# A change to a kernel

A Trainium2 kernel in Tile. Each change is traced through the code before it is run; then its result is given, and at the end why.

## The inputs

From the reference program:

~~~python
D_MODEL = 1024
BATCH = 1
SEQ = 2048
DEPTH = 1
PLE_DIM = 256
MLA_HEADS = 4
QK_NOPE_DIM = 128
QK_ROPE_DIM = 64
QK_HEAD_DIM = QK_NOPE_DIM + QK_ROPE_DIM
V_HEAD_DIM = 128
Q_LORA_RANK = 256
KV_LORA_RANK = 128
ROPE_THETA = 10000.0
MLA_WIDTH = MLA_HEADS * V_HEAD_DIM
Q_BLOCK = 128
MLSTM_HEADS = 4
MLSTM_HEAD_DIM = 128
MLSTM_WIDTH = MLSTM_HEADS * MLSTM_HEAD_DIM
CONV_WIDTH = 4
CHUNK = 64
D_MIX = MLA_WIDTH + MLSTM_WIDTH
IN_SIZES = (Q_LORA_RANK, KV_LORA_RANK, QK_ROPE_DIM, MLSTM_WIDTH, MLSTM_WIDTH, MLSTM_WIDTH, MLSTM_WIDTH, MLSTM_HEADS, MLSTM_HEADS)
D_IN = sum(IN_SIZES)
D_FF = ((8 * D_MODEL + 3 * 256 - 1) // (3 * 256)) * 256
EPS = 1e-6
kernel_name = "hymba_mla_mlstm_layer"
_drawn_inputs = setup_inputs
def setup_inputs(seed: int = 0) -> dict:
    key = jax.random.key(seed)
    ks = jax.random.split(key, 26)
    f32 = jnp.float32
    def nrm(k, shape, scale):
        return jax.random.normal(k, shape, f32) * scale
    def gain(k, shape):
        return 1.0 + 0.05 * jax.random.normal(k, shape, f32)
    L = DEPTH
    x = nrm(ks[0], (BATCH, SEQ, D_MODEL), 1.0)
    p = nrm(ks[1], (DEPTH, BATCH, SEQ, PLE_DIM), 1.0)
    offset = jax.random.randint(ks[2], (BATCH, 1), 0, 1024, dtype=jnp.int32)
    positions = (offset + jnp.arange(SEQ, dtype=jnp.int32)[None, :]).astype(jnp.int32)
    return {
        "x": x,
        "p": p,
        "positions": positions,
        "attn_pre_norm": gain(ks[3], (L, D_MODEL)),
        "attn_post_norm": gain(ks[4], (L, D_MODEL)),
        "w_in": nrm(ks[5], (L, D_MODEL, D_IN), D_MODEL ** -0.5),
        "q_norm": gain(ks[6], (L, Q_LORA_RANK)),
        "kv_norm": gain(ks[7], (L, KV_LORA_RANK)),
        "w_uq": nrm(ks[8], (L, Q_LORA_RANK, MLA_HEADS * QK_HEAD_DIM), Q_LORA_RANK ** -0.5),
        "w_ukv": nrm(ks[9], (L, KV_LORA_RANK, MLA_HEADS * (QK_NOPE_DIM + V_HEAD_DIM)), KV_LORA_RANK ** -0.5),
        "conv_w": nrm(ks[10], (L, CONV_WIDTH, 2 * MLSTM_WIDTH), CONV_WIDTH ** -0.5),
        "conv_b": nrm(ks[11], (L, 2 * MLSTM_WIDTH), 0.02),
        "gate_bias_i": nrm(ks[12], (L, MLSTM_HEADS), 0.1),
        "gate_bias_f": 3.0 + nrm(ks[13], (L, MLSTM_HEADS), 0.5),
        "mlstm_norm": gain(ks[14], (L, MLSTM_WIDTH)),
        "w_out": nrm(ks[15], (L, D_MIX, D_MODEL), D_MIX ** -0.5),
        "ffn_pre_norm": gain(ks[16], (L, D_MODEL)),
        "ffn_post_norm": gain(ks[17], (L, D_MODEL)),
        "w_gate": nrm(ks[18], (L, D_MODEL, D_FF), D_MODEL ** -0.5),
        "w_up": nrm(ks[19], (L, D_MODEL, D_FF), D_MODEL ** -0.5),
        "w_down": nrm(ks[20], (L, D_FF, D_MODEL), D_FF ** -0.5),
        "w_ple_proj": nrm(ks[21], (L, PLE_DIM, D_MODEL), PLE_DIM ** -0.5),
        "w_ple_gate": nrm(ks[22], (L, D_MODEL, D_MODEL), D_MODEL ** -0.5),
    }
def setup_inputs(seed=0):
    import zlib
    import numpy as np
    out = dict(_drawn_inputs(seed))
    spreads = {}
    factors = {'q_norm': 7.204,
     'kv_norm': 4.168,
     'conv_b': 28.607,
     'gate_bias_i': 200.0,
     'gate_bias_f': 30.832,
     'mlstm_norm': 8.0}
    for name, (base, spread) in spreads.items():
        noise = np.random.default_rng([zlib.crc32(name.encode()), seed]).standard_normal(out[name].shape)
        drawn = base * np.exp(spread * noise) if base else spread * noise
        out[name] = __import__('jax').numpy.asarray(drawn.astype(out[name].dtype))
    for name, factor in factors.items():
        out[name] = (out[name] * factor).astype(out[name].dtype)
    return out
~~~

## The kernel

This version passes the check below. Parts that the changes do not touch are left out, as marked.

~~~python
import math
from contextlib import ExitStack
import concourse.bass as bass
import concourse.tile as tile
from concourse import mybir
F32 = mybir.dt.float32
F32R = mybir.dt.float32r
I32 = mybir.dt.int32
AF = mybir.ActivationFunctionType
ALU = mybir.AluOpType
AX = mybir.AxisListType
PSUM = bass.MemoryType.PSUM
DRAM = bass.MemoryType.DRAM
P = 128
D = 1024
T = 2048
TB = 512
NB = T // TB
KD = D // P
# ... lines 20 to 22 left out
H = 4
# ... lines 24 to 29 left out
def two_pi_parts():
    import numpy as np
    from fractions import Fraction
    pi = Fraction("3.14159265358979323846264338327950288419716939937510582097494459")
    rest, parts = 2 * pi, []
    for _ in range(6):
        e = math.floor(math.log2(float(rest)))
        step = Fraction(2) ** (e - 10)
        part = (rest // step) * step
        parts.append(float(part))
        rest -= part
    return parts
# ... lines 42 to 48 stand in the diff
    def setup(self):
        nc, a = self.nc, self.a
        c = self.const = self.pool(self.ctx, "const")
        self.dram = self.pool(self.ctx, "dram", space=DRAM)
        def const(name, shape):
            t = c.tile(shape, F32, name=name)
            nc.scalar.dma_start(out=t, in_=a[name])
            return t
        self.vecs = const("vecs", [P, 48])
        self.ident = const("ident", [P, P])
        nc.vector.tensor_scalar(self.vecs[:, 8:10], self.vecs[:, 8:10], QK_SCALE, None, ALU.mult)
        self.convp = const("convp", [P, 40])
        self.ones = c.tile([P, P], F32, name="ones")
        nc.vector.memset(self.ones, 1.0)
        R = H * T // P
        self.cols = c.tile([P, 3, R], F32, name="g_cols")
        self.dec = c.tile([P, R], F32, name="g_dec")
        self.rmean = {}
        for n in (1024, 256, 128):
            self.rmean[n] = c.tile([P, 1], F32, name=f"rmean{n}")
# ... lines 69 to 75 stand in the diff
        self.so = [dt([H, P, 2 * TB], F32, name=f"so{i}") for i in range(2)]
        self.q_n = [dt([H, P, TB], F32, name=f"q_n{b}") for b in range(NB)]
        self.k_n = [dt([H, P, TB], F32, name=f"k_n{b}") for b in range(NB)]
        self.v_n = [dt([4, P, H * P], F32, name=f"v_n{b}") for b in range(NB)]
        self.q_r = [dt([2, P, TB], F32, name=f"q_r{b}") for b in range(NB)]
        self.k_r = [dt([64, TB], F32, name=f"k_r{b}") for b in range(NB)]
        self.mix = [dt([2 * H, P, TB], F32, name=f"mix{b}") for b in range(NB)]
        self.y1 = [dt([KD, P, TB], F32, name=f"y1_{b}") for b in range(NB)]
        self.h1 = [dt([KD, P, TB], F32, name=f"h1_{b}") for b in range(NB)]
# ... lines 85 to 91 stand in the diff
    def split(self, src, hi, lo, hi_eng="act", lo_eng="dve"):
        if hi_eng == "act":
            self.nc.scalar.copy(out=hi, in_=src)
        else:
            self.nc.vector.tensor_copy(out=hi, in_=src)
        self.tt(lo_eng, lo, src, hi.bitcast(F32), ALU.subtract)
    def mm3(self, out, w, x, start, stop):
        mm = self.nc.tensor.matmul
        mm(out, w[0], x[0], start=start, stop=False)
        mm(out, w[0], x[1], start=False, stop=False)
        mm(out, w[1], x[0], start=False, stop=stop)
    def rsqrt(self, pool, name, m, shape):
        v = self.nc.vector
        y = pool.tile(shape, F32, name=name + "_y", bufs=2)
        b = pool.tile(shape, F32, name=name + "_b", bufs=2)
        v.tensor_scalar(y.bitcast(I32), m.bitcast(I32), -0.5, MAGIC_RSQRT, ALU.mult, ALU.add)
        for _ in range(3):
            v.tensor_tensor(b, y, y, ALU.mult)
            v.scalar_tensor_tensor(b, b, -0.5, m, ALU.mult, ALU.mult)
            v.scalar_tensor_tensor(y, b, 1.5, y, ALU.add, ALU.mult)
        return y
    def rms_begin(self, pool, acc, n, name="nrm"):
        nc = self.nc
        st = self.aux()
        for j in range(4):
            nc.tensor.matmul(st[:, j:j + 1], acc[:, j * P:(j + 1) * P], self.rmean[n], start=True, stop=True)
# ... lines 118 to 142 stand in the diff
        return self.psx.tile([P, TB], F32, name="psx")
    def square_sum(self, acc, src, first, eng="pool"):
        nc, g = self.nc, self.g
        if first:
            nc.scalar.activation(out=acc, in_=src, func=AF.Square)
            return
        sq = g.tile([P, TB], F32, name="sq", bufs=self.sq_bufs)
        nc.scalar.activation(out=sq, in_=src, func=AF.Square)
        self.tt(eng, acc, acc, sq, ALU.add)
    def acc_tile(self):
        return self.g.tile([P, TB], F32, name="acc", bufs=self.acc_bufs)
    def load(self, src):
        t = self.g.tile([P, TB], F32, name="ld", bufs=self.ld_bufs)
        self.nc.sync.dma_start(out=t, in_=src)
        return t
    def x_pair(self, src, lo_eng="dve"):
        g = self.g
        hi = g.tile([P, TB], F32R, name="xh", bufs=28)
        lo = g.tile([P, TB], F32R, name="xl", bufs=28)
        self.split(src, hi, lo, "act", lo_eng)
        return hi, lo
    def w_pair(self, src, n=TB, lo_eng="dve"):
        g = self.g
        hi = g.tile([P, TB], F32R, name="wh", bufs=self.w_bufs)
        lo = g.tile([P, TB], F32R, name="wl", bufs=self.w_bufs)
        self.split(src[:, :n], hi[:, :n], lo[:, :n], "act", lo_eng)
        return hi, lo
    def w_load(self, src, n=TB):
        t = self.g.tile([P, TB], F32, name="wr", bufs=self.wr_bufs)
        self.nc.sync.dma_start(out=t[:, :n], in_=src)
        return t
    def x_ops(self, get):
        g, tt = self.g, self.tt
        ops = [[] for _ in range(7)]
# ... lines 177 to 184 stand in the diff
            ops[1].append(self.x_pair(t2, "pool"))
            ops[2].append(self.x_pair(b21, "pool"))
            tt("dve", b12, b22, b12, ALU.subtract)
            ops[3].append(self.x_pair(b12, "dve"))
            ops[4].append(self.x_pair(t1, "pool"))
            tt("dve", b21, t2, b21, ALU.subtract)
            ops[5].append(self.x_pair(b21, "dve"))
            ops[6].append(self.x_pair(b22, "pool"))
        return ops
    def w_ops(self, w1, w2):
        g, tt = self.g, self.tt
# ... lines 196 to 202 stand in the diff
        tt("dve", s2, s1, a11, ALU.subtract)
        o1 = self.w_pair(s2)
        o2 = self.w_pair(a12, lo_eng="pool")
        tt("pool", a21, a11, a21, ALU.subtract)
        o3 = self.w_pair(a21)
        o4 = self.w_pair(s1)
        o5 = self.w_pair(a22, lo_eng="pool")
        tt("dve", a12, a12, s2, ALU.subtract)
        o6 = self.w_pair(a12)
        return [o0, o1, o2, o3, o4, o5, o6]
    def strassen(self, xo, pairs, emit):
        nc, g, tt = self.nc, self.g, self.tt
        def ct():
            return g.tile([P, TB], F32, name="ct", bufs=self.ct_bufs)
        def prod(ps, w, x, kk, start, stop):
            s = slice(kk * P, (kk + 1) * P)
            self.mm3(ps, (w[0][:, s], w[1][:, s]), x[kk], start, stop)
        n = len(pairs)
        for j, (w1, w2) in enumerate(pairs):
            wo = self.w_ops(w1, w2)
            ps = [self.bank() for _ in range(7)]
            if j in (0, n - 1):
# ... lines 225 to 237 stand in the diff
            c1, u2, c2, u3, c5, c22 = (ct() for _ in range(6))
            nc.scalar.copy(out=c1, in_=p1)
            tt("dve", u2, p6, c1, ALU.add)
            nc.scalar.copy(out=c2, in_=p2)
            tt("pool", c1, c2, c1, ALU.add)
            emit(j, 0, 0, c1)
            tt("dve", u3, p7, u2, ALU.add)
            nc.scalar.copy(out=c5, in_=p5)
            tt("dve", c22, p5, u3, ALU.add)
            emit(j, 1, 1, c22)
            tt("dve", u3, u3, p4, ALU.subtract)
            emit(j, 1, 0, u3)
            tt("pool", u2, c5, u2, ALU.add)
            tt("dve", u2, p3, u2, ALU.add)
            emit(j, 0, 1, u2)
    def phase1(self):
        nc, a, V = self.nc, self.a, self.vecs
        st = ExitStack()
        with st:
            g = self.g = self.pool(st, "inp")
# ... lines 258 to 334 stand in the diff
                rot = []
                for i in range(2):
                    ps = self.bank()
                    for k in range(2):
# ... lines 339 to 345 stand in the diff
                    cs, sn = self.angles(b)
                    for z, (x, y, op) in enumerate(((0, 1, ALU.subtract), (1, 0, ALU.add))):
                        t1 = g.tile([P, TB], F32, name="ct", bufs=self.ct_bufs)
                        t2 = g.tile([P, TB], F32, name="ct", bufs=self.ct_bufs)
                        nc.vector.tensor_tensor(t1, rot[x], cs, ALU.mult)
                        nc.vector.tensor_tensor(t2, rot[y], sn, ALU.mult)
                        nc.gpsimd.tensor_tensor(t1, t1, t2, op)
                        nc.sync.dma_start(out=self.q_r[b][z], in_=t1)
                    self.rope_key(b, cs, sn)
    def angles(self, b):
        out = []
        for z in range(2):
            t = self.g.tile([P, TB], F32, name="ld", bufs=self.ld_bufs)
            for j in range(4):
                self.nc.sync.dma_start(out=t[32 * j:32 * j + 32, :], in_=self.cs[z, 32 * b:32 * b + 32, :])
            out.append(t)
        return out
    def rope_key(self, b, cs, sn):
        nc = self.nc
        tok = slice(b * TB, (b + 1) * TB)
        kc, ks = (self.g.tile([P, TB], F32, name="ld", bufs=self.ld_bufs) for _ in range(2))
        nc.sync.dma_start(out=kc[0:64], in_=self.kg[0:64, tok])
        nc.sync.dma_start(out=ks[0:32], in_=self.kg[32:64, tok])
        nc.sync.dma_start(out=ks[32:64], in_=self.kg[0:32, tok])
        nc.vector.tensor_tensor(kc[0:64], kc[0:64], cs[0:64], ALU.mult)
        nc.gpsimd.tensor_tensor(ks[0:64], ks[0:64], sn[0:64], ALU.mult)
# ... lines 372 to 410 stand in the diff
                    raws[i] = [g.tile([P, T2 + 3], F32, name="raw", bufs=2), 0]
                    raw = raws[i][0]
                    if tb == 0:
                        nc.gpsimd.memset(raw[:, 0:3], 0.0)
                    else:
                        nc.gpsimd.tensor_copy(out=raw[:, 0:3], in_=halo[:, i, :])
                raw = raws[i][0]
                nc.scalar.copy(out=raw[:, 3 + t * TB:3 + (t + 1) * TB], in_=c)
                raws[i][1] += 1
                if raws[i][1] == 2:
                    nc.gpsimd.tensor_copy(out=new_halo[:, i, :], in_=raw[:, T2:T2 + 3])
                    cw = self.convp[:, 5 * i:5 * i + 5]
                    for o in (0, TB):
                        cv = g.tile([P, TB], F32, name="cv", bufs=1)
                        nc.scalar.activation(out=cv, in_=raw[:, o:o + TB], func=AF.Identity,
                                             scale=cw[:, 0:1], bias=cw[:, 4:5])
                        for k in range(1, 4):
                            nc.vector.scalar_tensor_tensor(cv, raw[:, o + k:o + k + TB], cw[:, k:k + 1], cv,
                                                           ALU.mult, ALU.add)
                        nc.scalar.activation(out=cv, in_=cv, func=AF.Silu)
                        nc.sync.dma_start(out=self.qk[tb][i, :, o:o + TB], in_=cv)
            elif i < 16:
                nc.sync.dma_start(out=self.vT[tb][i - 12, :, t * TB:(t + 1) * TB], in_=c)
            else:
                h = i - 16
                nc.scalar.activation(out=c, in_=c, func=AF.Sigmoid)
                nc.gpsimd.tensor_tensor(c, c, V[:, 11 + h:12 + h].broadcast_to([P, TB]), ALU.mult)
# ... lines 438 to 487 stand in the diff
        with st:
            mp = self.mp = self.pool(st, "mlstm")
            self.psM = self.pool(st, "psM", bufs=2, space=PSUM)
            self.psO = self.pool(st, "psO", bufs=1, space=PSUM)
            self.psS = self.pool(st, "psS", bufs=3, space=PSUM)
            self.psT = self.pool(st, "psT", bufs=2, space=PSUM)
            self.Cst = mp.tile([P, H, 130], F32, name="Cst", bufs=2)
            nc.vector.memset(self.Cst, 0.0)
            self.mask2 = mp.tile([P, P], F32, name="mask2")
            nc.sync.dma_start(out=self.mask2, in_=a["mask_sl"])
            self.vaug = []
            for i in range(3):
                t = mp.tile([P, H, 130], F32, name=f"vaug{i}")
                nc.gpsimd.memset(t[:, :, 128:130], 1.0)
                self.vaug.append(t)
            self.attention(st)
    def gates(self):
# ... lines 505 to 507 left out
        R = H * NC
        def g(name, shape=(R, P)):
            return gp.tile(list(shape), F32, name="g_" + name, bufs=1)
        rows = []
        for _ in range(2):
            x = gp.tile([P, 4, P], F32, name="ct", bufs=self.ct_bufs)
# ... lines 514 to 516 left out
        self.rd = self.dram.tile([2, R, P], F32, name="g_rd")
        i16, f16 = rows[0:2]
        nc.sync.dma_start(out=i16, in_=self.kg[64:68].rearrange("h (c l) -> (h c) l", l=P))
        nc.sync.dma_start(out=f16, in_=self.kg[68:72].rearrange("h (c l) -> (h c) l", l=P))
        v.tensor_scalar(i16, i16, gb[:, 0:1], None, ALU.add)
        v.tensor_scalar(f16, f16, gb[:, 1:2], None, ALU.add)
        t, e = rows[2:4]
        v.scalar_tensor_tensor(t, f16, -1.0, f16, ALU.mult, ALU.max)
        act(out=e, in_=t, func=AF.Exp, scale=-1.0)
# ... lines 526 to 566 left out
    def mlstm(self, gi):
# ... lines 568 to 572 left out
        def bank():
            return self.psM.tile([P, TB], F32, name="ps_m")
# ... lines 575 to 582 left out
        for cc in range(2):
            c = 2 * gi + cc
            cs = slice(cc * P, (cc + 1) * P)
# ... lines 586 to 611 left out
            for hh in range(2):
                hs = (2 * hh, 2 * hh + 1)
                kv = bank().rearrange("p (a x) -> p a x", a=2)
# ... lines 615 to 642 left out
        for cc in range(2):
            cs = slice(cc * P, (cc + 1) * P)
# ... lines 645 to 649 left out
    def attention(self, st):
# ... lines 651 to 664 left out
        for h in range(H):
            self.kn, self.vn = [], []
            for qb in range(NB):
                self.kn.append(self.fetch(self.k_n[qb][h], "kn", 6))
                self.vn.append(self.fetch(self.v_n[qb][:, :, h * P:(h + 1) * P].rearrange("t p d -> p t d"), "vn", 6))
                if h == 0:
                    raw = ap.tile([P, TB], F32, name="araw", bufs=3)
                    for z in range(2):
                        nc.sync.dma_start(out=raw[64 * z:64 * z + 64], in_=self.k_r[qb])
                    hi, lo = (ap.tile([P, TB], F32R, name=f"kr{s}_{qb}") for s in range(2))
# ... lines 675 to 679 left out
    def fetch(self, src, name, bufs):
        ap = self.ap
        raw = ap.tile([P, TB], F32, name="araw", bufs=3)
# ... lines 683 to 686 left out
        hi = ap.tile([P, TB], F32R, name=name + "h", bufs=bufs)
        lo = ap.tile([P, TB], F32R, name=name + "l", bufs=bufs)
        self.split(raw, hi, lo, "act", "pool")
        return hi, lo
    def attend(self, h, qb):
# ... lines 692 to 695 left out
        raw = ap.tile([P, TB], F32, name="araw", bufs=3)
# ... lines 697 to 699 left out
        nc.scalar.copy(out=qr, in_=raw)
# ... lines 701 to 705 left out
        for j in range(4):
            qs = slice(j * P, (j + 1) * P)
            for c in range(nch):
                diag = c == qb
# ... lines 710 to 730 left out
        else:
            rs = ap.tile([P, 4], F32, name="rs", bufs=2)
# ... lines 733 to 739 left out
            v.tensor_tensor(fac, fac, rs.unsqueeze(2).broadcast_to([P, 4, nch]), ALU.mult)
        for c in range(nch):
            for j in range(4):
# ... lines 743 to 746 left out
                else:
                    nc.gpsimd.tensor_tensor(sl, sl, fac[:, j, c:c + 1].broadcast_to([P, w]), ALU.mult)
        o_ps = self.psO.tile([P, TB], F32, name="ps_o")
        nkt = 4 * qb + 4
        for kt in range(nkt):
            j0 = max(0, kt - 4 * qb)
            t_ps = self.psT.tile([P, TB], F32, name="ps_t")
            kc = slice((kt % 4) * P, (kt % 4 + 1) * P)
            for j in range(j0, 4):
                nc.tensor.transpose(t_ps[:, j * P:(j + 1) * P], pt[j, kt // 4][:, kc], self.ident)
            c0 = j0 * P
# ... lines 758 to 760 left out
            else:
                th = ap.tile([P, TB], F32R, name="pth", bufs=3)
                tl = ap.tile([P, TB], F32R, name="ptl", bufs=3)
                ph, pl = th[:, c0:], tl[:, c0:]
                a0, b0 = c0, 0
            nc.scalar.copy(out=ph[:, b0:], in_=t_ps[:, c0:])
            v.tensor_tensor(pl[:, b0:], t_ps[:, c0:], ph[:, b0:].bitcast(F32), ALU.subtract)
            vk = (vn[kt // 4][0][:, kc], vn[kt // 4][1][:, kc])
            self.mm3(o_ps[:, a0:], vk, (ph, pl), kt == 0, kt == nkt - 1)
        o = ap.tile([P, TB], F32, name="ao", bufs=2)
        nc.scalar.copy(out=o, in_=o_ps)
        nc.sync.dma_start(out=self.mix[qb][h], in_=o)
    def phase3(self):
        nc, a, V = self.nc, self.a, self.vecs
        st = ExitStack()
        with st:
            g = self.g = self.pool(st, "ffn")
# ... lines 778 to 784 stand in the diff
                for t in range(2):
                    accs[2 * tb + t] = self.acc_tile()
                seen = set()
                def emit(j, n, t, c):
                    b = 2 * tb + t
                    nc.sync.dma_start(out=dst[b][2 * j + n], in_=c)
                    self.square_sum(accs[b], c, b not in seen)
                    seen.add(b)
                self.strassen(xo, [(w[2 * j], w[2 * j + 1]) for j in range(nt // 2)], emit)
            acc1 = {}
            def first_norm(b, r):
                acc = self.acc_tile()
                for n in range(KD):
                    y = self.load(self.y1[b][n])
                    x = self.load(a["xT"][n, :, b * TB:(b + 1) * TB])
                    nc.vector.scalar_tensor_tensor(y, y, V[:, 16 + n:17 + n], r, ALU.mult, ALU.mult)
                    nc.vector.tensor_tensor(y, y, x, ALU.add)
                    nc.sync.dma_start(out=self.h1[b][n], in_=y)
                    self.square_sum(acc, y, n == 0)
                if b < 2:
                    self.later.append(lambda: rf.__setitem__(b, self.rms_begin(g, acc, 1024, f"rf{b}")))
                else:
                    self.rms_later(acc, 1024, lambda r: make_f(b, r))
            def make_f(b, r):
                for n in range(KD):
                    x = self.load(self.h1[b][n])
                    nc.vector.scalar_tensor_tensor(x, x, V[:, 24 + n:25 + n], r, ALU.mult, ALU.mult)
                    nc.sync.dma_start(out=self.f[b][n], in_=x)
                f_done.append(b)
            for tb in range(2):
                xo = self.x_ops(lambda k, t: self.load(self.mix[2 * tb + t][k]))
                linear(xo, a["w_out"], KD, tb, self.y1, acc1)
                for b in (2 * tb, 2 * tb + 1):
                    self.rms_later(acc1[b], 1024, lambda r, b=b: first_norm(b, r))
            for tb in range(2):
                def get(k, t):
                    b = 2 * tb + t
                    x = self.load(self.h1[b][k])
                    nc.vector.scalar_tensor_tensor(x, x, V[:, 24 + k:25 + k], r[t], ALU.mult, ALU.mult)
                    return x
# ... lines 825 to 833 left out
            for b in range(NB):
                xs = [self.x_pair(self.load(self.hf[b][k]), "pool" if k % 3 == 0 else "dve") for k in range(KF)]
                acc = self.acc_tile()
                for n in range(KD):
                    ps = self.bank()
# ... lines 839 to 847 left out
                    y = g.tile([P, TB], F32, name="ct", bufs=self.ct_bufs)
# ... lines 849 to 856 left out
    def second_norm(self, b, r):
        nc, V = self.nc, self.vecs
# ... lines 859 to 878 left out
    def embed(self, tb, xo):
        nc, a, g = self.nc, self.a, self.g
        pp = []
        for t in range(2):
            for k in range(2):
                x = self.load(a["pT"][k, :, (2 * tb + t) * TB:(2 * tb + t + 1) * TB])
                hi = g.tile([P, TB], F32R, name="acc", bufs=self.acc_bufs)
                lo = g.tile([P, TB], F32R, name="ppl", bufs=4)
# ... lines 887 to 889 left out
        def emit(j, n, t, c):
# ... lines 891 to 896 left out
            ps = self.aux()
# ... lines 898 to 904 left out
            else:
                hi, lo = xo[0][i] if i < 4 else xo[6 if t else 2][i - 4]
# ... lines 907 to 918 left out
def layout(inp):
# ... lines 920 to 931 left out
    kg = np.zeros((D, P), np.float32)
# ... lines 933 to 935 left out
    a["w_in"] = f(tiles(np.concatenate([w[:, 0:384], kg, mq, mk, mv, mo], axis=1)))
# ... lines 937 to 939 left out
    a["w_uq"] = f(tiles(np.concatenate(cols, axis=1)).transpose(1, 0, 2).reshape(P, 1536))
# ... lines 941 to 948 left out
    vecs = np.zeros((P, 48), np.float32)
# ... lines 950 to 958 left out
    a["ropec"] = f(np.tile(inv, 4)[:, None])
# ... lines 960 to 980 left out
~~~

## The check

Each version is built for the chip and then run in the instruction-level simulator with its race detector on. The run must end, and the outputs must be finite and agree with the reference within bounds. A version can fail by a data race, a semaphore race, a deadlock, NaN or inf, wrong values, a read of memory that it has not written, or a refusal by the build. The simulator fills memory that was never written with NaN and refuses most reads of bytes that still belong to an earlier tile. Tile gives a tile its slot at its first write; tiles of one tag take their slots in the order in which the code first writes them, while other ready work may be reordered; a deadlock over slots is found when the kernel is built.

## Change 1, to the kernel above

~~~diff
--- before.py
+++ after.py
@@ -42,7 +42,7 @@
 class Layer:
     def __init__(self, ctx, tc, a):
         self.ctx, self.tc, self.nc, self.a = ctx, tc, tc.nc, a
-        self.later = []
+        self.later, self.side = [], []
     def pool(self, stack, name, bufs=1, space=None):
         kw = {} if space is None else {"space": space}
         return stack.enter_context(self.tc.tile_pool(name=name, bufs=bufs, **kw))
@@ -69,7 +69,6 @@
             nc.vector.memset(self.rmean[n], 1.0 / n)
         dt = self.dram.tile
         self.lat_raw = [dt([3, P, TB], F32, name=f"lat_raw{b}") for b in range(NB)]
-        self.lat = [dt([3, P, TB], F32, name=f"lat{b}") for b in range(NB)]
         self.kg = dt([72, T], F32, name="kg")
         self.qk = [dt([8, P, 2 * TB], F32, name=f"qk{i}") for i in range(2)]
         self.vT = [dt([H, P, 2 * TB], F32, name=f"vT{i}") for i in range(2)]
@@ -85,7 +84,6 @@
         self.hf = [dt([KF, P, TB], F32, name=f"hf{b}") for b in range(NB)]
         self.y2 = [dt([KD, P, TB], F32, name=f"y2_{b}") for b in range(NB)]
         self.f = [dt([KD, P, TB], F32, name=f"f{b}") for b in range(NB)]
-        self.u = [dt([KD, P, TB], F32, name=f"u{b}") for b in range(2)]
         self.h2 = [dt([KD, P, TB], F32, name=f"h2_{b}") for b in range(NB)]
     def tt(self, eng, out, x, y, op):
         (self.nc.gpsimd if eng == "pool" else self.nc.vector).tensor_tensor(out=out, in0=x, in1=y, op=op)
@@ -118,25 +116,35 @@
         m = pool.tile([P, 4], F32, name=name + "_m", bufs=2)
         nc.vector.tensor_scalar(m, st[:, 0:4], EPS, None, ALU.add)
         return self.rsqrt(pool, name, m, [P, 4])
-    def rms_end(self, pool, y):
+    def rms_diag(self, pool, y):
+        dg = pool.tile([P, 4, P], F32, name="tt", bufs=self.tt_bufs)
+        self.nc.vector.tensor_tensor(dg, self.ident.unsqueeze(1).broadcast_to([P, 4, P]),
+                                     y.unsqueeze(2).broadcast_to([P, 4, P]), ALU.mult)
+        return dg
+    def rms_end(self, pool, y, dg=None):
         nc = self.nc
+        if dg is None:
+            dg = self.rms_diag(pool, y)
         rb = self.aux()
-        for j in range(4):
-            dg = pool.tile([P, P], F32, name="nrm_dg", bufs=1)
-            nc.vector.tensor_scalar(dg, self.ident, y[:, j:j + 1], None, ALU.mult)
-            nc.tensor.matmul(rb[:, j * P:(j + 1) * P], self.ones, dg, start=True, stop=True)
+        nc.tensor.matmul(rb, self.ones, dg.rearrange("p a b -> p (a b)"), start=True, stop=True)
         r = pool.tile([P, TB], F32, name="nrm_r", bufs=2)
         nc.scalar.copy(out=r, in_=rb)
         return r
     def rms_later(self, acc, n, then):
         def begin():
             y = self.rms_begin(self.g, acc, n)
-            self.later.append(lambda: then(self.rms_end(self.g, y)))
+            def diag():
+                dg = self.rms_diag(self.g, y)
+                self.later.append(lambda: then(self.rms_end(self.g, y, dg)))
+            self.later.append(diag)
         self.later.append(begin)
     def run_later(self):
         todo, self.later = self.later, []
         for f in todo:
             f()
+    def tick(self):
+        if self.side:
+            self.side.pop(0)()
     def bank(self):
         return self.ps.tile([P, TB], F32, name="ps")
     def aux(self):
@@ -177,8 +185,8 @@
         for kk in range(4):
             b11, b12 = get(kk, 0), get(kk, 1)
             b21, b22 = get(4 + kk, 0), get(4 + kk, 1)
-            t1 = g.tile([P, TB], F32, name="tt", bufs=2)
-            t2 = g.tile([P, TB], F32, name="tt", bufs=2)
+            t1 = g.tile([P, TB], F32, name="tt", bufs=self.tt_bufs)
+            t2 = g.tile([P, TB], F32, name="tt", bufs=self.tt_bufs)
             ops[0].append(self.x_pair(b11, "pool"))
             tt("dve", t1, b12, b11, ALU.subtract)
             tt("dve", t2, b22, t1, ALU.subtract)
@@ -196,7 +204,7 @@
         a11, a12 = self.w_load(w1[:, 0:512]), self.w_load(w1[:, 512:1024])
         a21, a22 = self.w_load(w2[:, 0:512]), self.w_load(w2[:, 512:1024])
         def tmp():
-            return g.tile([P, TB], F32, name="st", bufs=2)
+            return g.tile([P, TB], F32, name="tt", bufs=self.tt_bufs)
         s1, s2 = tmp(), tmp()
         tt("pool", s1, a21, a22, ALU.add)
         o0 = self.w_pair(a11, lo_eng="pool")
@@ -225,13 +233,16 @@
                 for kk in range(4):
                     for i in range(7):
                         prod(ps[i], wo[i], xo[i], kk, kk == 0, kk == 3)
-                    if kk == 1:
+                        if i in (2, 5):
+                            self.tick()
+                    if kk in (0, 2):
                         self.run_later()
             else:
                 for i in range(7):
                     for kk in range(4):
                         prod(ps[i], wo[i], xo[i], kk, kk == 0, kk == 3)
-                    if i == 3:
+                    self.tick()
+                    if i in (1, 3, 5):
                         self.run_later()
             self.run_later()
             p1, p6, p2, p7, p5, p4, p3 = ps
@@ -258,77 +269,154 @@
             self.ps = self.pool(st, "ps", bufs=7, space=PSUM)
             self.psx = self.pool(st, "psx", bufs=1, space=PSUM)
             self.ld_bufs, self.w_bufs, self.ct_bufs = 5, 7, 8
-            self.wr_bufs, self.acc_bufs, self.sq_bufs = 5, 2, 1
-            halo = None
-            rs, xo = {}, {}
-            def x_src(k, b):
-                return a["xT"][k, :, b * TB:(b + 1) * TB]
-            def stats(t, get):
-                acc = self.acc_tile()
-                for k in range(KD):
-                    self.square_sum(acc, get(k, t), k == 0, "pool" if k % 2 else "dve")
-                return acc
-            def next_u(t, r):
-                for k in range(KD):
-                    x = self.load(x_src(k, 2 + t))
-                    nc.vector.scalar_tensor_tensor(x, x, V[:, k:k + 1], r, ALU.mult, ALU.mult)
-                    nc.sync.dma_start(out=self.u[t][k], in_=x)
-            def next_stats(t):
-                acc = stats(t, lambda k, t: self.load(x_src(k, 2 + t)))
-                self.rms_later(acc, 1024, lambda r: next_u(t, r))
+            self.wr_bufs, self.acc_bufs, self.sq_bufs, self.tt_bufs = 5, 2, 1, 3
+            self.acc_l, self.y_l = {}, {}
+            x0, rs = self.lead()
             def ops(get):
                 def unit(k, t):
                     x = get(k, t)
                     nc.vector.scalar_tensor_tensor(x, x, V[:, k:k + 1], rs[t], ALU.mult, ALU.mult)
                     return x
                 return self.x_ops(unit)
-            self.rope_tables()
-            first = {}
-            def keep(k, t):
-                if (k, t) not in first:
-                    if k == 7:
-                        x = g.tile([P, TB], F32, name="ld", bufs=self.ld_bufs)
+            def next_x(k, t):
+                return self.load(a["xT"][k, :, (2 + t) * TB:(3 + t) * TB])
+            ys = {}
+            def next_stats():
+                for t in range(2):
+                    acc = self.acc_tile()
+                    for k in range(KD):
+                        self.square_sum(acc, next_x(k, t), k == 0, "pool" if k % 2 else "dve")
+                        yield
+                    self.later.append(lambda t=t, acc=acc: ys.__setitem__(t, self.rms_begin(g, acc, 1024, "ys")))
+            self.side = list(self.rope_steps())
+            halo = self.project(0, ops(lambda k, t: x0[k, t]), None, next_stats())
+            while 1 not in ys:
+                self.run_later()
+            rs = [self.rms_end(g, ys[t]) for t in range(2)]
+            self.queries(0)
+            xo = ops(next_x)
+            self.project(1, xo, halo, None)
+            self.queries(1)
+    def lead(self):
+        nc, a, g, V = self.nc, self.a, self.g, self.vecs
+        w, n = {}, 4
+        def weight(i, o):
+            raw = self.w_load(a["w_in"][i][:, o * 512:(o + 1) * 512])
+            if (i, o) == (3, 1):
+                hi, lo = (g.tile([P, TB], F32R, name="ct", bufs=self.ct_bufs) for _ in range(2))
+                self.split(raw, hi, lo, "act", "pool")
+                return hi, lo
+            return self.w_pair(raw, lo_eng="pool" if i % 2 else "dve")
+        x0, rs = {}, {}
+        for t in range(2):
+            ps = [self.bank() for _ in range(n)]
+            acc = self.acc_tile()
+            for k in range(KD):
+                if k % 4 == 0:
+                    x = g.tile([P, TB], F32, name="ld", bufs=self.ld_bufs)
+                else:
+                    x = g.tile([P, TB], F32, name="xh" if k % 4 < 3 and (k != 6) else "xl", bufs=28)
+                nc.sync.dma_start(out=x, in_=a["xT"][k, :, t * TB:(t + 1) * TB])
+                x0[k, t] = x
+                hi = g.tile([P, TB], F32R, name="xh", bufs=28)
+                lo = g.tile([P, TB], F32R, name="xl", bufs=28)
+                nc.scalar.activation(out=hi, in_=x, func=AF.Copy, scale=V[:, k:k + 1])
+                nc.vector.scalar_tensor_tensor(lo, x, V[:, k:k + 1], hi.bitcast(F32), ALU.mult, ALU.subtract)
+                for i in range(n):
+                    if t == 0 and k % 4 == 0:
+                        w[i, k // 4] = weight(i, k // 4)
+                    s = slice(k % 4 * P, (k % 4 + 1) * P)
+                    wi = w[i, k // 4]
+                    self.mm3(ps[i], (wi[0][:, s], wi[1][:, s]), (hi, lo), k == 0, k == KD - 1)
+                self.square_sum(acc, x, k == 0, "pool")
+            rs[t] = self.rms_end(g, self.rms_begin(g, acc, 1024))
+            for i in (2, 3, 0, 1):
+                c = g.tile([P, TB], F32, name="ct", bufs=self.ct_bufs)
+                nc.vector.tensor_tensor(c, ps[i], rs[t], ALU.mult)
+                self.latent(0, i, t, c)
+        return x0, rs
+    def latent(self, tb, i, t, c):
+        nc = self.nc
+        b = 2 * tb + t
+        if i == 3:
+            nc.sync.dma_start(out=self.kg[:, b * TB:(b + 1) * TB], in_=c[:72])
+            return
+        nc.sync.dma_start(out=self.lat_raw[b][i], in_=c)
+        kind = "kv" if i == 2 else "q"
+        first = (b, kind) not in self.acc_l
+        if first:
+            self.acc_l[b, kind] = self.acc_tile()
+        acc = self.acc_l[b, kind]
+        self.square_sum(acc, c, first)
+        if i == 2 or not first:
+            def begin():
+                self.y_l[b, kind] = self.rms_begin(self.g, acc, 128 if i == 2 else 256, "y" + kind)
+            self.later.append(begin)
+    def put(self, ps, dst, shape=None):
+        c = self.g.tile([P, TB], F32, name="ct", bufs=self.ct_bufs)
+        self.nc.scalar.copy(out=c, in_=ps)
+        self.nc.sync.dma_start(out=dst, in_=c if shape is None else c.rearrange("p (j d) -> p j d", j=shape))
+    def keys_values(self, tb):
+        nc, a, g, V = self.nc, self.a, self.g, self.vecs
+        st = {}
+        def normalise(t):
+            b = 2 * tb + t
+            if t == 0:
+                for z in range(2):
+                    st[z] = g.tile([P, 2 * TB + 3], F32R, name="raw", bufs=2)
+            x = self.load(self.lat_raw[b][2])
+            r = self.rms_end(g, self.y_l[b, "kv"])
+            nc.vector.scalar_tensor_tensor(x, x, V[:, 10:11], r, ALU.mult, ALU.mult)
+            s = slice(t * TB, (t + 1) * TB)
+            self.split(x, st[0][:, s], st[1][:, s], "act", "pool")
+        def weight(c0):
+            raw = self.w_load(a["w_ukv"][:, c0:c0 + 256], 256)
+            hi, lo = (g.tile([P, 256], F32R, name="wu" + z, bufs=1) for z in "hl")
+            self.split(raw[:, :256], hi, lo, "act", "pool")
+            st["w", c0] = hi, lo
+        def k_step(hh, i, t):
+            w = st["w", hh * 256]
+            s, x = slice(i * P, (i + 1) * P), slice(t * TB, (t + 1) * TB)
+            ps = self.aux()
+            self.mm3(ps, (w[0][:, s], w[1][:, s]), (st[0][:, x], st[1][:, x]), True, True)
+            self.put(ps, self.k_n[2 * tb + t][2 * hh + i])
+        def v_step(hh, t, jj):
+            w = st["w", 512 + hh * 256]
+            ps = self.aux()
+            for j in range(2):
+                s = slice(t * TB + (2 * jj + j) * P, t * TB + (2 * jj + j + 1) * P)
+                self.mm3(ps[:, j * 256:(j + 1) * 256], (st[0][:, s], st[1][:, s]), w, True, True)
+            dst = self.v_n[2 * tb + t][2 * jj:2 * jj + 2, :, hh * 256:(hh + 1) * 256]
+            self.put(ps, dst.rearrange("j p d -> p j d"), 2)
+        steps = [lambda: normalise(0), lambda: normalise(1)]
+        order = [c for hh in range(2) for c in (hh * 256, 512 + hh * 256)]
+        for n, c0 in enumerate(order):
+            new = []
+            hh = (c0 % 512) // 256
+            for x in range(2):
+                for y in range(2):
+                    if c0 < 512:
+                        new.append(lambda hh=hh, x=x, y=y: k_step(hh, x, y))
                     else:
-                        x = g.tile([P, TB], F32, name="xh" if k % 4 < 2 else "xl", bufs=28)
-                    nc.sync.dma_start(out=x, in_=x_src(k, t))
-                    first[k, t] = x
-                return first[k, t]
-            for k in (0, 4, 1, 5, 2, 6, 3, 7):
-                for t in range(2):
-                    keep(k, t)
-            for t in range(2):
-                rs[t] = self.rms_end(g, self.rms_begin(g, stats(t, keep), 1024))
-            xo = ops(keep)
-            halo = self.project(0, xo, None, next_stats)
-            self.up_proj(0)
-            xo = self.x_ops(lambda k, t: self.load(self.u[t][k]))
-            self.project(1, xo, halo, None)
-            self.up_proj(1)
-    def up_proj(self, tb):
-        nc, a, g = self.nc, self.a, self.g
-        lat = [[self.x_pair(self.load(self.lat[2 * tb + t][i]), "pool") for i in range(3)] for t in range(2)]
-        def put(ps, dst):
-            c = g.tile([P, TB], F32, name="ct", bufs=self.ct_bufs)
-            nc.scalar.copy(out=c, in_=ps)
-            nc.sync.dma_start(out=dst, in_=c)
-        def weight(name, c0):
-            return self.w_pair(self.w_load(a[name][:, c0:c0 + 512]), lo_eng="pool")
-        wk, wv = weight("w_ukv", 0), weight("w_ukv", 512)
+                        new.append(lambda hh=hh, x=x, y=y: v_step(hh, x, y))
+            at = len(steps) - (1 if n == 0 else 3)
+            old = steps[at]
+            steps[at] = lambda old=old, c0=c0: (old(), weight(c0))
+            steps += new
+        return steps
+    def queries(self, tb):
+        nc, a, g, V = self.nc, self.a, self.g, self.vecs
+        lat = []
         for t in range(2):
             b = 2 * tb + t
-            ckv = lat[t][2]
-            for h in range(H):
-                ps = self.bank()
-                s = slice(h * P, (h + 1) * P)
-                self.mm3(ps, (wk[0][:, s], wk[1][:, s]), ckv, True, True)
-                put(ps, self.k_n[b][h])
-            for j in range(4):
-                ps = self.bank()
-                s = slice(j * P, (j + 1) * P)
-                self.mm3(ps, (ckv[0][:, s], ckv[1][:, s]), wv, True, True)
-                put(ps, self.v_n[b][j])
+            r = self.rms_end(g, self.y_l[b, "q"])
+            lat.append([])
+            for i in range(2):
+                x = self.load(self.lat_raw[b][i])
+                nc.vector.scalar_tensor_tensor(x, x, V[:, 8 + i:9 + i], r, ALU.mult, ALU.mult)
+                lat[t].append(self.x_pair(x, "pool"))
         for i0 in (2, 0, 1):
-            w = weight("w_uq", i0 * 512)
+            w = self.w_pair(self.w_load(a["w_uq"][:, i0 * 512:(i0 + 1) * 512]), lo_eng="pool")
             for t in range(2):
                 b = 2 * tb + t
                 cq = lat[t]
@@ -339,7 +427,7 @@
                         s = slice((2 * i + k) * P, (2 * i + k + 1) * P)
                         self.mm3(ps, (w[0][:, s], w[1][:, s]), cq[k], k == 0, k == 1)
                     if i0 < 2:
-                        put(ps, self.q_n[b][2 * i0 + i])
+                        self.put(ps, self.q_n[b][2 * i0 + i])
                     else:
                         rot.append(ps)
                 if i0 == 2:
@@ -372,39 +460,26 @@
         nc.vector.tensor_tensor(kc[0:32], kc[0:32], ks[0:32], ALU.subtract)
         nc.vector.tensor_tensor(kc[32:64], kc[32:64], ks[32:64], ALU.add)
         nc.sync.dma_start(out=self.k_r[b], in_=kc[0:64])
-    def project(self, tb, xo, halo, between):
+    def project(self, tb, xo, halo, stats):
         nc, a, g, V = self.nc, self.a, self.g, self.vecs
         T2 = 2 * TB
         new_halo = g.tile([P, 8, 3], F32, name="halo", bufs=2)
-        raws, acc_q, acc_kv = {}, {}, {}
-        order = [(2, 3), (0, 1)] + [(4 + 2 * i, 5 + 2 * i) for i in range(8)]
-        def normalise(b, idx, r, g0):
-            for j, i in enumerate(idx):
-                x = self.load(self.lat_raw[b][i])
-                nc.vector.scalar_tensor_tensor(x, x, V[:, g0 + j:g0 + j + 1], r, ALU.mult, ALU.mult)
-                nc.sync.dma_start(out=self.lat[b][i], in_=x)
+        raws = {}
+        order = [(12, 13)] + [(4 + 2 * i, 5 + 2 * i) for i in range(4)] + [(14, 15), (16, 17), (18, 19)]
+        if tb == 1:
+            order = [(2, 3), (0, 1)] + order
         def emit(j, n, t, c):
             i = order[j][n]
+            at = i, t
             b = 2 * tb + t
-            if tb == 1 and (j, n, t) == (3, 0, 0):
+            if tb == 1 and at == (4, 0):
                 self.gates()
-            if between is not None and j in (5, 6) and (n, t) == (0, 0):
-                between(j - 5)
-            if i == 3:
-                nc.sync.dma_start(out=self.kg[:, b * TB:(b + 1) * TB], in_=c[:72])
-            elif i < 3:
-                nc.sync.dma_start(out=self.lat_raw[b][i], in_=c)
-                accs, last = (acc_kv, True) if i == 2 else (acc_q, t in acc_q)
-                if t not in accs:
-                    accs[t] = self.acc_tile()
-                    self.square_sum(accs[t], c, True)
-                else:
-                    self.square_sum(accs[t], c, False)
-                if last:
-                    if i == 2:
-                        self.rms_later(accs[t], 128, lambda r: normalise(b, (2,), r, 10))
-                    else:
-                        self.rms_later(accs[t], 256, lambda r: normalise(b, (0, 1), r, 8))
+            if stats is not None and (n, t) != (0, 1):
+                next(stats, None)
+            if at == (14, 0):
+                self.side += self.keys_values(tb)
+            if i < 4:
+                self.latent(tb, i, t, c)
             elif i < 12:
                 i -= 4
                 if i not in raws:
@@ -438,50 +513,62 @@
                 nc.sync.dma_start(out=self.so[tb][h, :, t * TB:(t + 1) * TB], in_=c)
         w = a["w_in"]
         self.strassen(xo, [(w[p], w[q]) for p, q in order], emit)
+        while self.side:
+            self.tick()
         return new_halo
-    def rope_tables(self):
+    def rope_steps(self):
         nc, a, g = self.nc, self.a, self.g
         v, stt, ts, tt = nc.vector, nc.vector.scalar_tensor_tensor, nc.vector.tensor_scalar, nc.vector.tensor_tensor
         c2 = two_pi_parts()
-        def tl(name, dt=F32):
-            return g.tile([P, TB], dt, name="xh", bufs=28)
-        pos = tl("pos", I32)
-        for b in range(NB):
-            nc.scalar.dma_start(out=pos[32 * b:32 * b + 32, :],
-                                in_=a["positions"][b * TB:(b + 1) * TB].partition_broadcast(32))
-        r = tl("r")
-        ropec = g.tile([P, 1], F32, name="ropec")
-        nc.scalar.dma_start(out=ropec, in_=a["ropec"])
-        v.tensor_copy(out=r, in_=pos)
-        ts(r, r, ropec[:, 0:1], None, ALU.mult)
-        k, kh, kl = tl("k"), tl("kh", F32R), tl("kl")
-        for parts in (c2, c2[:4]):
+        f = math.factorial
+        m = {}
+        self.cs = self.dram.tile([2, P, TB], F32, name="cs")
+        def load():
+            ropec = m["ropec"] = g.tile([P, 1], F32, name="ropec")
+            nc.scalar.dma_start(out=ropec, in_=a["ropec"])
+            t = [g.tile([P, 2 * TB + 3], F32, name="raw", bufs=2) for _ in range(2)]
+            r, k, kl, kh = (t[i // 2][:, i % 2 * TB:(i % 2 + 1) * TB] for i in range(4))
+            pos = k.bitcast(I32)
+            for b in range(NB):
+                nc.scalar.dma_start(out=pos[32 * b:32 * b + 32, :],
+                                    in_=a["positions"][b * TB:(b + 1) * TB].partition_broadcast(32))
+            v.tensor_copy(out=r, in_=pos)
+            ts(r, r, ropec[:, 0:1], None, ALU.mult)
+            m["t"] = r, k, kl, kh
+        def turns():
+            r, k, kl, kh = m["t"]
             ts(k, r, 1.0 / (2.0 * math.pi), MAGIC_ROUND, ALU.mult, ALU.add)
             ts(k, k, MAGIC_ROUND, None, ALU.subtract)
-            v.tensor_copy(out=kh, in_=k)
-            tt(kl, k, kh.bitcast(F32), ALU.subtract)
+            v.tensor_copy(out=kh.bitcast(F32R), in_=k)
+            tt(kl, k, kh, ALU.subtract)
+        def reduce(parts):
+            r, k, kl, kh = m["t"]
             for c in parts:
-                stt(r, kh.bitcast(F32), -c, r, ALU.mult, ALU.add)
+                stt(r, kh, -c, r, ALU.mult, ALU.add)
                 stt(r, kl, -c, r, ALU.mult, ALU.add)
-        h, z, s, co = tl("h"), tl("z"), tl("s"), tl("c")
-        ts(h, r, 0.5, None, ALU.mult)
-        tt(z, h, h, ALU.mult)
-        f = math.factorial
-        ts(s, z, 1.0 / f(13), None, ALU.mult)
-        for d, sg in ((11, -1), (9, 1), (7, -1), (5, 1), (3, -1)):
-            stt(s, s, sg / f(d), z, ALU.add, ALU.mult)
-        stt(s, s, 1.0, h, ALU.add, ALU.mult)
-        ts(co, z, 1.0 / f(12), None, ALU.mult)
-        for d, sg in ((10, -1), (8, 1), (6, -1), (4, 1), (2, -1)):
-            stt(co, co, sg / f(d), z, ALU.add, ALU.mult)
-        ts(co, co, 1.0, None, ALU.add)
-        sin, cos = k, kl
-        stt(sin, s, 2.0, co, ALU.mult, ALU.mult)
-        stt(cos, s, -2.0, s, ALU.mult, ALU.mult)
-        ts(cos, cos, 1.0, None, ALU.add)
-        self.cs = self.dram.tile([2, P, TB], F32, name="cs")
-        nc.scalar.dma_start(out=self.cs[0], in_=cos)
-        nc.scalar.dma_start(out=self.cs[1], in_=sin)
+        def square():
+            h, co, s, z = m["t"]
+            ts(h, h, 0.5, None, ALU.mult)
+            tt(z, h, h, ALU.mult)
+            ts(s, z, 1.0 / f(13), None, ALU.mult)
+            ts(co, z, 1.0 / f(12), None, ALU.mult)
+        def series(w, coefs):
+            h, co, s, z = m["t"]
+            x = co if w else s
+            for d, sg in coefs:
+                stt(x, x, sg / f(d), z, ALU.add, ALU.mult)
+        def last():
+            h, co, s, z = m["t"]
+            stt(s, s, 1.0, h, ALU.add, ALU.mult)
+            ts(co, co, 1.0, None, ALU.add)
+            stt(h, s, 2.0, co, ALU.mult, ALU.mult)
+            stt(z, s, -2.0, s, ALU.mult, ALU.mult)
+            ts(z, z, 1.0, None, ALU.add)
+            nc.scalar.dma_start(out=self.cs[0], in_=z)
+            nc.scalar.dma_start(out=self.cs[1], in_=h)
+        return [load, turns, lambda: reduce(c2[:3]), lambda: reduce(c2[3:]), turns, lambda: reduce(c2[:4]), square,
+                lambda: series(0, ((11, -1), (9, 1), (7, -1), (5, 1), (3, -1))),
+                lambda: series(1, ((10, -1), (8, 1), (6, -1), (4, 1), (2, -1))), last]
     def phase2(self):
         nc, a = self.nc, self.a
         st = ExitStack()
@@ -778,7 +865,7 @@
             self.ps = self.pool(st, "ps", bufs=7, space=PSUM)
             self.psx = self.pool(st, "psx", bufs=1, space=PSUM)
             self.ld_bufs, self.w_bufs, self.ct_bufs = 5, 7, 7
-            self.wr_bufs, self.acc_bufs, self.sq_bufs = 5, 4, 1
+            self.wr_bufs, self.acc_bufs, self.sq_bufs, self.tt_bufs = 5, 4, 1, 4
             rf, f_done = {}, []
             self.h2_done = 0
             def linear(xo, w, nt, tb, dst, accs, copy_eng="act"):
~~~

### Trace

1. The diff in order.
 - `self.side` joins `self.later`; DRAM tiles `lat` and `u` go.
 - `rms_diag` builds a [P,4,P] tile in tag `tt`; `rms_end` issues one 512-column matmul into an `aux` bank; `rms_later` gains a stage; `tick` pops `side`.
 - `x_ops` and `w_ops` temporaries share tag `tt` (3 slots in phase 1, 4 in phase 3); tag `st` goes.
 - `strassen` calls `tick` and `run_later` more often.
 - `phase1` uses `lead`, which parks x0 in `ld`, `xh` and `xl` and computes the first four output tiles directly.
 - New `latent`, `put`, `keys_values`, `queries`; tags `wuh`, `wul`, `raw` (as F32R).
 - `project` takes a `stats` generator and a new `order`.
 - `rope_steps` works in two `raw` tiles.

2. `rms_diag`: `dg[p,a,b] = ident[p,b] * y[p,a]`. Flattened, column a*128+b holds y[b,a] on partition b. `ones.T @ dg` gives y[b,a] in column a*128+b, the same values as the four old matmuls. 512 fp32 columns are one 2 KiB bank, the limit the Trainium skill's PSUM page gives for one matmul. This closes.

3. Space in phase 1. Out: `nrm_dg` 512 and `st` 2*2048 = 4096. In: one more `tt` slot, 2048; `wuh` and `wul`, 1024 each, 2048; the small `ys`, `ykv`, `yq` statistics, about 18 slots of some tens of bytes. The net is near zero. Phase 3 replaces 2+2 slots by 4 and loses 512. Growth is small.

4. `lead` in PSUM: n = 4 banks for t=0 and 4 for t=1 from 7. The second group's fourth bank needs one release from t=0. `ps[2]` of t=0 is read by the multiply with `rs[0]`, which precedes the t=1 bank use in code and needs only `psx`. This closes.

5. `lead` weights: tag `wh` has 7 slots. Eight pairs (i, o) for i 0..3, o 0..1 are needed, and (3,1) goes to `ct`. 7 in `wh` and `wl`, 2 of 8 in `ct`. The results c of t=0 rotate in the remaining 6 `ct` slots. This fits.

6. Where x0 lives. For k%4 == 0, k = 0, 4: `ld`, two per t, 4 of 5 slots. Otherwise `"xh" if k % 4 < 3 and (k != 6) else "xl"`: k=1 (1), k=2 (2), k=5 (1) go to `xh`; k=3 (3), k=6 (excluded), k=7 (3) go to `xl`. Over both t: 6 tiles in `xh`, 6 in `xl`. The rotating hi and lo of `lead` end with their matmuls: at t=1, k=7, that leaves 22 free slots in each tag. No trouble inside `lead`.

7. Question: does `x_ops` fit in 28 slots of `xl` while x0 is still there? `unit` scales x in place, so b11, b12, b21, b22 are x0 tiles themselves. Every `x_pair` takes one `xh` and one `xl` slot and keeps both: `strassen` reads every `xo[i][kk]` for every weight pair j, and it is called only after `ops` returns. Seven pairs per kk.
 - kk=0 reads k=0, 4 (`ld`). `xl`: 6 parked + 7 = 13.
 - kk=1 reads k=1, 5 (`xh`). `xl`: 6 + 14 = 20.
 - kk=2 reads k=2 (`xh`) and k=6 (`xl`). `xl` peak: 6 + 21 = 27; after it k=6 goes free, 4 + 21 = 25.

8. kk=3, the last trip: b11, b12 = x0[3,0], x0[3,1]; b21, b22 = x0[7,0], x0[7,1]; all four in `xl`. 25 slots used, 3 free.
 - Pair 0 (b11), pair 1 (t2), pair 2 (b21): 28 used.
 - `tt("dve", t1, b12, b11, ALU.subtract)` was b11's last read, so b11 goes free: pair 3 (b12) takes it, 28 used.
 - b12's last read is pair 3, so pair 4 (t1) takes its slot, 28 used.
 - `tt("dve", b21, t2, b21, ALU.subtract)` writes b21 in place, then `ops[5].append(self.x_pair(b21, "dve"))`. Its lo needs a slot. Holders: 21 from earlier trips, 5 from this one, b21, b22, which is 28. The first write of this lo is `src - hi` with src = b21, so b21 cannot be released before it; b22 is read afterwards by pair 6.
 The live set at that write is 21 + 6 + 2 = 29 tiles in 28 slots.

9. Can any of the 28 be released by reordering? The 26 lo tiles are read by matmuls of `strassen`, whose accumulations run through every j up to the last weight pair. Those last readings come later and also need the pairs of kk=3, among them this lo. b22's last reader is pair 6, whose lo is a later tile of the same tag and so comes after this one. No release is possible without the blocked write: a cycle over slots on every schedule.

10. Check of the count against the passing version: there `if k == 7` put k=7 in `ld`, and `xl` held k=2, 3, 6. In its kk=3, `xl` began at 21 + 2 = 23, with b21 and b22 in `ld`; the seven pairs then used 5 free slots plus those of b11 and b12, exactly 28. The same arithmetic admits the old code and stops the new one by one slot. `xh` in the new code holds nothing parked at kk=3: 21 + 7 = 28, which fits.

11. Remaining places. `rope_steps`: four [P,TB] slices of two `raw` tiles; `pos` shares k's bytes and is consumed by the copy to r before `turns` writes k. `self.cs` gets its data in `last`, before `queries(0)`, because `project` drains `side`. In `keys_values` the two `raw` tiles are wanted once (12,13), the first order pair, and the conv pairs are past. `next_stats` yields 16 times, 3 per j over 8 j gives 24 calls. These close; `activation(func=AF.Copy, scale=V[:, k:k+1])` is a form whose builder treatment is not shown, and the Trainium skill's ScalarE page allows a [128,1] pointer scale.

12. Weighing: the slot shortage in `xl` at pair 5 of kk=3 in the first `ops` call is certain on every schedule and shows up while slots are assigned at build, before any value is computed. Nothing else found ranks ahead. The forecast is a deadlock over the slots of tag `xl`.

Verdict before the run: it deadlocks (chance of passing: 4 in 100).

### Result

The version deadlocked.

~~~text
DeadlockException: Deadlock detected!
Tile ld_1051 (needed by I-1052, InstDMACopy from kernel.py::164) is waiting for a slot of tag 'ld' (without tag= or offset=, a tile's tag is its name) of pool 'inp' (bufs=5); all of that tag's slots are held by ld_1044, ld_150, ld_256, ld_413, ld_495.
Tile wr_1069 (needed by I-1070, InstDMACopy from kernel.py::180) is waiting for a slot of tag 'wr' (without tag= or offset=, a tile's tag is its name) of pool 'inp' (bufs=5); all of that tag's slots are held by wr_1067, wr_777, wr_779, wr_781, wr_783.
Tile acc_412 (needed by I-431, InstActivation from kernel.py::155) is waiting for a slot of tag 'acc' (without tag= or offset=, a tile's tag is its name) of pool 'inp' (bufs=2); all of that tag's slots are held by acc_392, acc_400.
Tile sq_471 (needed by I-472, InstActivation from kernel.py::158) is waiting for a slot of tag 'sq' (without tag= or offset=, a tile's tag is its name) of pool 'inp' (bufs=1); all of that tag's slots are held by sq_450.
Tile raw_1429 (needed by I-1430, InstMemset from kernel.py::489) is waiting for a slot of tag 'raw' (without tag= or offset=, a tile's tag is its name) of pool 'inp' (bufs=2); all of that tag's slots are held by raw_1227, raw_1238.
If the tiles on a line above must be live at the same time, raise bufs= for their tag or give some of them another tag.
  line 1063, in kernel: with tile.TileContext(nc, schedule_with_timeline_sim=True) as tc:
~~~

## Trying a fix

The deciding wait is `acc_412`, with both slots under `acc_392` and `acc_400`. In `lead`, t=0 ends with `latent`, whose kv and q sums take both; their `rms_begin` sits in `self.later`, first run in `project`. The t=1 `acc_tile` stands earlier, and its own `rms_begin` precedes theirs in the single `psx` slot. `sq_450` waits on the same sum, hence `sq_471`; the `ld`, `wr` and `raw` lines follow. The `self.latent(0, i, t, c)` loop sets it off. Statistics can be drained per t; more `acc` slots would cost space. Two cycles hide behind it: step 8's 29 tiles in `xl`, and `nrm_r` (2 slots), where both `rs` stay live across `queries(0)`, whose waiting loads fill `ld` before `next_x`.

~~~diff
--- before.py
+++ after.py
@@ -293,6 +293,6 @@
             while 1 not in ys:
                 self.run_later()
+            self.queries(0)
             rs = [self.rms_end(g, ys[t]) for t in range(2)]
-            self.queries(0)
             xo = ops(next_x)
             self.project(1, xo, halo, None)
@@ -313,5 +313,5 @@
             acc = self.acc_tile()
             for k in range(KD):
-                if k % 4 == 0:
+                if k % 4 == 0 or (k, t) == (7, 1):
                     x = g.tile([P, TB], F32, name="ld", bufs=self.ld_bufs)
                 else:
@@ -335,4 +335,5 @@
                 nc.vector.tensor_tensor(c, ps[i], rs[t], ALU.mult)
                 self.latent(0, i, t, c)
+            self.run_later()
         return x0, rs
     def latent(self, tb, i, t, c):
~~~

Draining after each t frees both sums before the next `acc_tile`. With x0[7, 1] as fifth `ld` tile, `xl` starts the last trip at 24 and peaks at 28; `ld` is exactly full until `x_ops` begins to free it. Running `queries(0)` first leaves `nrm_r` two slots. No tile is added, so space is unchanged. The small counts are tight, and the left-out parts of phase 3, with the extra stage of `rms_later`, are the main remaining risk. Chance of passing: 72 in 100.

The patched version passed the check.

The pass shows that with the three hunks together the check finds no slot cycle and no race; the patched version was not run on a chip. No hunk was tested alone, so the `xl` and `nrm_r` cycles rest on the code. The patch cures the fault for the check and keeps the change. It gives up some freedom: t=0's latent reductions take `psx` before t=1's norm, and the second half's `rs` follow `queries(0)`.

## Why change 1 failed

The deciding rule is the one the check states: a tile gets its slot at its first write, and tiles of one tag are first written in code order. A deferred reduction may therefore not have a tile that stands, in the order of its tag, behind a tile whose first write needs the slot the reduction would free. That order alone blocks it, however many slots the tag has. The `psx` link is read from the code; the message names only the slots. Before the change, latent sums arose only in `project`, after both leading sums were reduced.

By the code the same rule covers the two further cycles. A slot can never come free where a remaining use of every holder waits for the very tile that asks for it, as with the pair tiles of `x_ops` beside x0[7,0] and x0[7,1] in `xl`. It is so again with the two `nrm_r` tiles kept for `ops(next_x)` while `queries(0)` asks for a third. The old code put k=7 in `ld`, and made `r` for `self.u` before `up_proj(0)`.

On a chip. The build stops while the instructions are being ordered, so no program exists and nothing reaches a chip.

The trace in hindsight. The reported cause was missed: no step counts tag `acc`. Steps 7 to 9 decided the forecast, on a different shortage. Their recount holds: at kk=3 `xl` starts at 21 + 4 = 25, and pair 5 needs 21 + 6 + 2 = 29 tiles in 28 slots. The message does not list `xl`, so this fault is supported by the code only (not run alone). The patched version lacks it: with x0[7,1] in `ld`, `xl` starts that trip at 24 and reaches 28, and `xh` still peaks at 28.

Step 12 is false in "Nothing else found ranks ahead": t=1's leading sum, the third live tile in a two-slot tag, blocks t=1's norm, which the first `ops` call needs. Step 6's "No trouble inside `lead`" holds for the tags it counts, `ld`, `xh` and `xl`, and not for `acc`.

Step 11 places the `raw` tiles of `keys_values` at (12,13), the first order pair. The code queues these steps at `at == (14, 0)`, in the pair (14,15), which does come after the conv pairs. Step 11 also looks at `queries(0)` for `self.cs` alone and does not count `nrm_r`, where both `rs` are held across that call.

The failing run does not settle the scale form left open in step 11, but the patched version keeps that `AF.Copy` line with its `scale=V[:, k:k + 1]` and passed, so the build accepts it.

To carry over. When a change creates accumulators earlier but leaves their reduction in a deferred list, count live tiles of that tag up to the call that runs the list, and check whether a tile of the reduction stands in the same tag behind a tile of work that itself needs a new accumulator. Finding one slot shortage does not end the count: go through each tag in code order.
